# A change to a kernel

A Trainium2 kernel in raw Bass. Each change is traced through the code before it is run; then its result is given, and at the end why.

## The inputs

From the reference program:

~~~python
D_MODEL = 1024
BATCH = 1
SEQ = 256
DEPTH = 2
HEAD_DIM = 64
N_HEADS_TOTAL = D_MODEL // HEAD_DIM
N_HEADS_A = N_HEADS_TOTAL // 4
N_HEADS_B = N_HEADS_TOTAL // 4
N_HEADS_C = N_HEADS_TOTAL // 2
N_KV_C = N_HEADS_C // 4
N_IDX_HEADS = 4
IDX_DIM = HEAD_DIM
TOPK_MAX = 256
WINDOW = 128
BLOCK = 128
ROPE_THETA = 10000.0
NORM_EPS = 1e-6
MIX_WIDTH = N_HEADS_TOTAL * HEAD_DIM
D_FF = -(-8 * D_MODEL // (3 * 256)) * 256
_COLS = (N_HEADS_A * HEAD_DIM, HEAD_DIM, HEAD_DIM,
         N_IDX_HEADS * IDX_DIM, IDX_DIM, N_IDX_HEADS,
         N_HEADS_B * HEAD_DIM, N_HEADS_B * HEAD_DIM, N_HEADS_B * HEAD_DIM,
         N_HEADS_C * HEAD_DIM, N_KV_C * HEAD_DIM, N_KV_C * HEAD_DIM)
IN_COLS = sum(_COLS)
CTX_LEN = 256
GRID_W = 64
EPS = 1e-6
A_HEADS = 4
A_QK = 128
A_V = 256
A_WIDTH = A_HEADS * A_V
A_CHUNK = 64
F_BIAS_LO = 3.0
F_BIAS_HI = 6.0
B_HEADS = 8
B_QK = 64
B_V = 128
B_WIDTH = B_HEADS * B_V
B_QBLOCK = 128
ROPE_AXIS_DIM = B_QK // 2
C_GROUPS = 4
N_BRANCH = 3
def setup_inputs(seed=0):
    out = dict(first_inputs(seed))
    for name, value in second_inputs(seed + 1).items():
        if name != "x":
            out[name + "_2"] = value
    return out
def setup_inputs(seed=0):
    import zlib
    import numpy as np
    out = dict(_drawn_inputs(seed))
    spreads = {}
    factors = {'ln1': 3.11,
     'ln2': 6.24,
     'qn_a': 8.0,
     'kn_a': 8.0,
     'qn_c': 8.0,
     'kn_c': 8.0,
     'sinks': 8.0,
     'g_out': 5.735,
     'norm_w_2': 8.0,
     'b_ada_2': 3.649,
     'a_norm_w_2': 8.0,
     'q_norm_w_2': 8.0,
     'k_norm_w_2': 8.0,
     'lambda_q1_2': 8.0,
     'lambda_k1_2': 8.0,
     'lambda_q2_2': 6.339,
     'lambda_k2_2': 8.0,
     'subln_w_2': 8.0}
    for name, (base, spread) in spreads.items():
        noise = np.random.default_rng([zlib.crc32(name.encode()), seed]).standard_normal(out[name].shape)
        drawn = base * np.exp(spread * noise) if base else spread * noise
        out[name] = jnp.asarray(drawn.astype(out[name].dtype))
    for name, factor in factors.items():
        out[name] = (out[name] * factor).astype(out[name].dtype)
    return out
~~~

## The kernel

This version passes the check below. Parts that the changes do not touch are left out, as marked.

~~~python
import numpy as np
import concourse.bass as bass
from concourse import mybir
from contextlib import ExitStack
P = 128
T = 256
D = 1024
KC = D // P
DEPTH = 2
D_FF = 2816
FC = D_FF // P
BEGUN = 1
BIG = 1.0e30
GONE = -3.0e38
TOPK = T // 4
PLACE = (0, 2, 1, 3)
EPS = 1e-6
UNIT = KC * P
V_UNITS, QK_UNITS, WO_UNITS, FF_UNITS, DOWN_UNITS = 4, 16, KC, 2 * FC, 3 * KC
FIRST_UNITS = V_UNITS + QK_UNITS + WO_UNITS + FF_UNITS + DOWN_UNITS
SECOND = [("ag", 2), ("aqk", 8), ("av", 8), ("az", 8), ("ao", 8), ("amerge", 16),
          ("bq", 8), ("bk", 8), ("bv", 8), ("bz", 8), ("cu", 8), ("bmerge", 16),
          ("cz", 8), ("cmerge", 16), ("out", 8)]
SECOND_UNITS = sum(n for _, n in SECOND)
MOD1, MOD2 = 48, 24
STRIP = P // 4
GROUP = 4 * 4 * P
LAYER_GROUPS = MOD1 * P // GROUP
FIRST_GROUPS = DEPTH * LAYER_GROUPS
GROUPS = FIRST_GROUPS + DEPTH * MOD2 * P // GROUP
STEPS = GROUPS * KC
LEAD = KC
BESIDE = LAYER_GROUPS
LAYER_STEPS = (2 + BESIDE) * KC, 3 * KC
BESIDE_HALVES = 2 * BESIDE * KC
BESIDE_FIRST = 2 * (LEAD + 2 * KC)
IN_UNITS = V_UNITS + QK_UNITS
VALUES, QUERY_C, QUERY_A = 4, 10, 14
KEYS = (3, 2)
SWAPPED = (8, 9)
GAIN_OF = {2: 8, 3: 7, **{QUERY_C + i: 3 for i in range(4)}, QUERY_A: 0, QUERY_A + 1: 0}
ROPES = ((0, 2), (2, 1), (3, 2), (6, 2), (8, 2), (10, 2))
TURNS = len(ROPES)
KEY_ROPES = {2: 1}
INDEX_KEYS = (2, 5)
HEADS = {"c0": (6, (3, 4), 1, 4, 0), "c1": (8, (4, 3), 2, 6, 64), "a": (10, (5, 2), 0, 0, 128),
         "b": (12, 14, 3, 2, 256)}
SCORED = [(g, n) for g in ("b", "c0", "c1", "a") for n in range(2)]
SOFT = SCORED[2:]
TILES = [("c0", 0), ("b", 0), ("c0", 1), ("b", 1), ("c1", 0), ("c1", 1), ("a", 0), ("a", 1)]
PARITY = {"c0": 0, "b": 1, "c1": 0, "a": 1}
QK_STEPS, TURN_STEPS = 8, 8
# ... lines 53 to 60 stand in the diff
def _places(sizes):
    at, out = 0, {}
    for name, n in sizes:
        out[name] = at
        at += n
    return out, at
CONST, COMMON_W = _places([("ident", P), ("ones", P), ("heads", P)])
FIRST_CONST, FIRST_W = _places([("rot", P), ("cos", T), ("sin", T), ("causal", 2 * T), ("strict", 2 * T),
                                ("band", 2 * T)])
SECOND_CONST, SECOND_W = _places([("axrot", P), ("axcos", T), ("axsin", T), ("lower", P), ("upper", P),
                                  ("dft", 6 * P)])
CONST.update({k: COMMON_W + v for k, v in [*FIRST_CONST.items(), *SECOND_CONST.items()]})
CONST_W = COMMON_W + max(FIRST_W, SECOND_W)
PAR1, PAR1_W = _places([("ln1", KC), ("ln2", KC), ("bmod", MOD1), ("gain", 9), ("gout", KC),
                        ("sinks", 8)])
PAR2, PAR2_W = _places([("norm", KC), ("bada", MOD2), ("bif", 1), ("anorm", KC), ("qn", 1),
                        ("kn", 1), ("subln", 1)])
def constants():
    f = np.float32
    first, second = np.zeros((P, COMMON_W + FIRST_W), f), np.zeros((P, COMMON_W + SECOND_W), f)
    r = np.arange(P)
    def put(name, a):
        c = second if name in SECOND_CONST else first
        c[:a.shape[0], CONST[name]:CONST[name] + a.shape[1]] = a
    put("ident", np.eye(P, dtype=f))
    put("ones", np.ones((P, P), f))
    put("heads", (r[:, None] // 64 == r[None, :] // 64).astype(f))
    def rotation(half):
        m = np.zeros((P, P), f)
        for o in range(P):
            if o % (2 * half) < half:
                m[o + half, o] = -1.0
            else:
                m[o - half, o] = 1.0
        return m
    put("rot", rotation(32))
    put("axrot", rotation(16))
    inv = (1.0 / (f(10000.0) ** (np.arange(0, 64, 2, dtype=f) / f(64)))).astype(f)
    ang = inv[r % 32][:, None] * np.arange(T, dtype=f)[None, :]
    put("cos", np.cos(ang))
    put("sin", np.sin(ang))
    inv = (f(10000.0) ** (-np.arange(0, 32, 2, dtype=f) / f(32))).astype(f)
    t = np.arange(T)
    pos = np.where((r % 64 < 32)[:, None], (t // 64)[None, :], (t % 64)[None, :]).astype(f)
    ang = inv[r % 16][:, None] * pos
    put("axcos", np.cos(ang))
    put("axsin", np.sin(ang))
    q = (np.arange(2)[None, :, None] * P + r[:, None, None])
    s = np.arange(T)[None, None, :]
    put("causal", np.where(s <= q, 0, -BIG).astype(f).reshape(P, 2 * T))
    put("strict", np.where(s < q, 0, -BIG).astype(f).reshape(P, 2 * T))
    put("band", np.where((s <= q) & (q - s < 128), 0, -BIG).astype(f).reshape(P, 2 * T))
    put("lower", np.where(r[:, None] <= r[None, :], 0, -BIG).astype(f))
    put("upper", np.where(r[:, None] >= r[None, :], 0, -BIG).astype(f))
    angle = lambda freq: 2 * np.pi * ((r[:, None] * freq[None, :]) % T) / T
    even, odd = np.arange(P, 0, -2), np.arange(P - 1, 0, -2)
    rows, more = angle(even), angle(odd)
    zero = np.ones((P, 1))
    tables = [np.cos(rows), zero, np.sin(rows[:, 1:]), np.cos(more), np.sin(more)]
    for o in range(2):
        cols = angle(2 * r + o)
        tables += [np.cos(cols), np.sin(cols)]
    put("dft", (np.concatenate(tables, 1) / 16).astype(f))
    return first, second[:, COMMON_W:]
def build(nc, stream, mods, consts, consts2, par1, par2, lam, ccols, xT, ctxT, outT):
    f32, f32r, bf16 = mybir.dt.float32, mybir.dt.float32r, mybir.dt.bfloat16
    ALU, ACT, AX = mybir.AluOpType, mybir.ActivationFunctionType, mybir.AxisListType
    PER = FIRST_UNITS
    ctx = ExitStack()
    def sb(name, shape, dt=f32):
        return ctx.enter_context(nc.sbuf_tensor(name, shape, dt))
    def sem(name):
        return ctx.enter_context(nc.semaphore(name))
    C = sb("C", [P, CONST_W])
    XX = sb("XX", [P, KC, 2 * T])
    with nc.sbuf_tensor("ARF", [P, 16416], f32) as ARF:
        pass
    AR = sb("AR", [P, 16416], f32r)
    WH = sb("WH", [P, 4, KC, P], f32r)
    WL = sb("WL", [P, 4, KC, P], f32r)
    RAW = sb("RAW", [P, 4, KC // 2, P])
    P1 = sb("P1", [P, DEPTH, PAR1_W])
    P2 = sb("P2", [P, DEPTH, PAR2_W])
    CC = sb("CC", [P, 3, KC])
    CA = sb("CA", [P, 3, KC])
    CT = sb("CT", [P, 2, 3, KC])
    M1 = sb("M1", [P, DEPTH, MOD1])
    A1 = sb("A1", [P, DEPTH, 2, KC])
    M2 = sb("M2", [P, DEPTH, MOD2, 2])
    A2 = sb("A2", [P, DEPTH, KC, 2])
    COL = sb("COL", [P, 64])
    EPSC = sb("EPSC", [P, 2])
    UC = sb("UC", [P, 8, 4])
    LM = sb("LM", [P, 2 * DEPTH + 2 * DEPTH])
    LR = sb("LR", [P, 2, DEPTH])
    BC = sb("BC", [P, 2, 8])
    QN = sb("QN", [P, 3, 64])
    QV2 = M1[:, :, :].rearrange("p a b -> p (a b)")[:, 0:64]
    OC = P1[:, :, :].rearrange("p a b -> p (a b)")[:, 0:16 * KC].rearrange("p (i a b) -> p i a b", i=4, a=KC)
    with nc.sbuf_tensor("WORK", [P, 22528], f32) as WORK:
        pass
    WR = sb("WR", [P, 22528], f32r)
    def const(name, n=P):
        return C[:, CONST[name]:CONST[name] + n]
    ident, ones, heads = const("ident"), const("ones"), const("heads")
    X = XX[:, :, T:2 * T]
    H1 = AR[:, 0:2 * KC * T].rearrange("p (s k t) -> p s k t", s=2, k=KC)
    HID = AR[:, 2 * KC * T:2 * KC * T + 2 * FC * T].rearrange("p (s k t) -> p s k t", s=2, k=FC)
    OS = AR[:, 2 * KC * T:4 * KC * T].rearrange("p (s k t) -> p s k t", s=2, k=KC)
    def work(at, *shape, of=WORK):
        n = int(np.prod(shape))
        v = of[:, at:at + n]
        names = "abcd"[:len(shape)]
        if len(shape) > 1:
            v = v.rearrange(f"p ({' '.join(names)}) -> p {' '.join(names)}",
                            **{names[i]: shape[i] for i in range(len(shape))})
        return v
    F = work(0, QK_UNITS, T)
    V = work(4096, 2, 512)
    OT = work(5120, 2, 16, 64)
    VK, YK = work(5120, 3, T), work(5888, 3, T)
    SM = work(7168, 2, 4, T)
    PR = work(9216, 2, 4, T)
    SQK, SQQ = work(9216, 3, T), work(9984, 6, T)
    PT = work(11264, 2, 3, 4, P)
    RO, SN = work(11520, 2, 2, T), work(12544, 2, 2, T)
    WK = work(14336, 2, T)
    SQO = [work(at, T) for at in (14848, 14848 + T, 0, T)]
    PRX = [XX[:, 4 * n:4 * n + 4, 0:T] for n in range(2)]
# ... lines 190 to 196 stand in the diff
    MT = work(20992, 16, STRIP)
    CW = work(21504, KC, STRIP)
    RS = work(20480, 2, T)
    SQ = work(7168, KC, T)
    NX = work(9216, KC, T)
    STK = work(15360, 4, T)
    OSUM, OMS, OV, OY = (work(20480 + 32 * i, 2, 16) for i in range(4))
    BAND, IDB, SELB = (work(at, n).bitcast(bf16) for at, n in ((21760, T), (22016, STRIP * 2), (22080, T)))
    BAND, SELB = (x.rearrange("p (n t) -> p n t", n=2) for x in (BAND, SELB))
    QRS, QV = work(22336, 2, 3, 4), work(22360, 2, 3, 4)
    TOP = work(22384, 2, 8)
    H2 = AR[:, 0:8192].rearrange("p (s k t) -> p s k t", s=2, k=KC)
    Y2 = AR[:, 8192:16384].rearrange("p (s k t) -> p s k t", s=2, k=KC)
    YB = work(0, KC, 2 * T)
    KB = work(4096, KC, 2 * T)
    V2 = work(8192, 4, D)
    ACC = work(12288, KC, 2 * T)
    SQ2 = work(12288, KC, 2 * T)
    GT = work(12288, 2 * T)
    GI, GF, CF = work(12800, 2, 2 * T), work(13824, 2, 2 * T), work(14848, 2, 2 * T)
    QKH, QKL = (work(4096 * i, KC, 2 * T, of=WR) for i in range(2))
    VH = AR[:, 8192:8192 + 16 * (T + 2)].rearrange("p (b h c) -> p b h c", b=4, h=4)
    VL = AR[:, 12320:16416].rearrange("p (b h c) -> p b h c", b=4, h=4)
    HT = work(0, 4, 4, 2 * P)
    EBF, EBL = (work(8192, 2, 10, P, of=x) for x in (WORK, WR))
    CM, TG = work(8192, 2, 2 * T), work(10752, 2, 2 * T)
    G = work(12288, KC, 2 * T)
    CMX = work(16384, 2, 2 * T, of=WR)
    NMS, NMD = (work(17408 + 1024 * i, 2, 2 * T) for i in range(2))
    EBH = work(19456, 2, 10, P, of=WR)
    WASTE = work(10752, 4, 2 * P)
    EC, DEN = work(22272, 8, 4), work(22304, 4)
    MSQ, RSQ, VSQ = (work(22308 + 16 * i, 4, 4) for i in range(3))
    PICK = work(22402, 4, of=WR)
    NX2, RS2 = work(16384, KC, 2 * T), work(20480, 2, 2 * T)
    SG, SZ = work(20480, 2, 2 * T), work(21504, 2, 2 * T)
    SQB, RB = work(16384, 2, 2 * T), work(17408, 2, 2 * T)
    TC, TS = work(18432, 2, T), work(18944, 2, T)
    PB, WT = work(19456, 2, 2, 2 * T), work(21504, 2, 4, P)
    YS = work(21504, 2, 2 * T)
    FOLD, SINES = work(17408, 4, T), work(18432, 4, 2, P)
    VP = work(19456, 2, 2 * T)
    SZ2 = work(12288, KC, 2 * T, of=ARF)
    SQH = work(16384, 2, 2 * T)
    LAM, LT = work(11264, DEPTH, 4, 64), work(11776, 2, DEPTH, 64)
    PS = ctx.enter_context(nc.psum_tensor("PS", [P, 8, 512], f32))
    consts_in, consts2_in = sem("consts_in"), sem("consts2_in")
    c_in, common_in, x_in, later_in = sem("c_in"), sem("common_in"), sem("x_in"), sem("later_in")
    raw_full = [sem(f"raw_full{i}") for i in range(4)]
    hi_done = sem("hi_done")
    lo_done = [sem("lo_done_dve"), sem("lo_done_pool")]
    unit_done = sem("unit_done")
    bank_read = [sem(f"bank_read{i}") for i in range(4)]
    mod_full = [sem(f"mod_full{i}") for i in range(4)]
    raw_far = [sem(f"lead_full_then_raw_far{h}") for h in range(4)]
    lead_full = raw_far + [sem(f"lead_full{h}") for h in range(8, 2 * LEAD)]
    mod_used, group_read, mods_ready = (sem(n) for n in ("mod_used", "group_read", "mods_ready"))
    dve_chain, act_chain = sem("dve_chain"), sem("act_chain")
    cexp, cact = sem("cexp"), sem("cact")
    sq_done, sum_done, rstd_done = sem("sq_done"), sem("sum_done"), sem("rstd_done")
    sq_added, ctx_sq, ctx_added = sem("sq_added"), sem("ctx_sq"), sem("ctx_added")
    nx_done, nhi_done, norm_done = sem("nx_done"), sem("nhi_done"), sem("norm_done")
    ms_done, mr_done, rx_done, k_normed = sem("ms_done"), sem("mr_done"), sem("rx_done"), sem("k_normed")
    stats_done, qs_read, qs_done, band_done, sel_done = (
        sem(n) for n in ("stats_done", "qs_read", "qs_done", "band_done", "sel_done"))
    index_done, index_read, stick_read = sem("index_done"), sem("index_read"), sem("stick_read")
    sticks, c_spread = sem("sticks"), sem("c_spread")
    mod_read = sem("mod_read")
    rot_done, cosd, rot_read = sem("rot_done"), sem("cosd"), sem("rot_read")
    rope_done = sem("rope_done")
    scores, masked, exped = sem("scores"), sem("masked"), sem("exped")
    turned, pt_ready, pv_done, o_read = sem("turned"), sem("pt_ready"), sem("pv_done"), sem("o_read")
    o_summed = sem("o_summed")
    bl, bq = sem("bl"), sem("bq")
    osum, ors, o_scaled, o_turned, ohi, olo = (sem(n) for n in ("osum", "ors", "o_scaled", "o_turned", "ohi", "olo"))
    ffsig, ffhi, ff_done = sem("ffsig"), sem("ffhi"), sem("ff_done")
    out_done = sem("out_done")
    lam_r, lam_e, swapped = sem("lam_r"), sem("lam_e"), sem("swapped")
    gprep, gdve, gexp, gturn, uc_done = (sem(n) for n in ("gprep", "gdve", "gexp", "gturn", "uc_done"))
    st_done, nm_full, nms = (sem(n) for n in ("st_done", "nm_full", "nms"))
    qk_hi, v_hi, cm_hi, cm_done = (sem(n) for n in ("qk_hi", "v_hi", "cm_hi", "cm_done"))
    ehi, elo, heads_sq, heads_rs, heads_normed, heads_turned = (
        sem(n) for n in ("ehi", "elo", "heads_sq", "heads_rs", "heads_normed", "heads_turned"))
    nmd, decayed, weighted, num_done, post_done = (sem(n) for n in ("nmd", "decayed", "weighted", "num_done", "post_done"))
    q2_read, q2_root, swap_read, prx = (sem(n) for n in ("q2_read", "q2_root", "swap_read", "prx"))
    sq2, sum2, var2, root2, on2, ot2 = (sem(n) for n in ("sq2", "sum2", "var2", "root2", "on2", "ot2"))
    o_sig = sem("o_sig")
    sig_done, gated, yhi, y_done = (sem(n) for n in ("sig_done", "gated", "yhi", "y_done"))
    c_copied, acc_done, ahi, a_done = (sem(n) for n in ("c_copied", "acc_done", "ahi", "a_done"))
    pms, prs, pscaled, prot, pcos, psin, p_done = (
        sem(n) for n in ("pms", "prs", "pscaled", "prot", "pcos", "psin", "p_done"))
    s2, mx2, ex2, w2, t2, wt2, pv2, ob2 = (sem(n) for n in ("s2", "mx2", "ex2", "w2", "t2", "wt2", "pv2", "ob2"))
    f1, f1_read, f2, f2_read, f_copied = (sem(n) for n in ("f1", "f1_read", "f2", "f2_read", "f_copied"))
    block = ctx.enter_context(nc.Block())
    total = DEPTH * PER + DEPTH * SECOND_UNITS
    class Chain:
        def __init__(self, eng, s):
            self.eng, self.s, self.n = eng, s, 0
        def __call__(self, ins):
            ins.then_inc(self.s, 1)
            self.n += 1
        def wait(self):
            self.eng.wait_ge(self.s, self.n)
    def earlier(u):
        layer = (FIRST_UNITS - DOWN_UNITS + KC) // 4
        done = min(u // FIRST_UNITS, DEPTH)
        return done * layer + (u - done * FIRST_UNITS) // 4
    def evicted(eng, u):
        eng.wait_ge(bank_read[u % 4], earlier(u) + 1)
    INDEX = PS[:, 5:7, :].rearrange("p a (b t) -> p (a b) t", b=2)
    def banks(n):
        return PS[:, 2 * n:2 * n + 2, :].rearrange("p a (b t) -> p (a b) t", b=2)
    def exchange(u):
        return u < DEPTH * PER and u % PER in SWAPPED
    def prepared(n):
        return n - sum(1 for l in range(DEPTH) for x in SWAPPED if l * PER + x < n)
# ... lines 313 to 319 stand in the diff
        skipped = (u - prepared(u)) // 2
        if not widened(u):
            return u // 2 + 1 - skipped - (WIDE_TURNS if u >= WIDE_END else 0)
        turn = (u - WIDE_FROM) // 4 + 1
        return 1 + turn if u % 4 >= 2 else WIDE_FROM // 2 - skipped + turn
    def raw_wait(eng, u, half, units_on=0):
        eng.wait_ge(raw_signal(u, half), 16 * raw_uses(u) + (4 if widened(u) else 8) * units_on)
    def order(group):
        return group if group < LAYER_GROUPS else group - BESIDE
    def by_head(x):
        return x.rearrange("p (a b) -> p b a", a=2)
    def looped(eng, base, count, step, body):
        with eng.Fori(0, count // step) as i:
            for j in range(step):
                body(i, j)
    def stages(l):
        at, out = DEPTH * FIRST_UNITS + l * SECOND_UNITS, {}
        for name, n in SECOND:
            out[name] = at
            at += n
        return out
    def cover(d, c, l):
        low = 2 * l
        if d == 0:
            return [(max(c, low), 4)]
        found = {0: [(0, 1), (2, 4)], 1: [(0, 4)], 2: [(2, 3)], 3: [(2, 4)]}[c]
        return [(max(a, low), b) for a, b in found if b > low]
    def beyond(d, c, l):
        out = []
        for a, b in cover(d, c, l):
            if a <= c < b:
                out += [(a, c), (c + 1, b)]
            else:
                out.append((a, b))
        return [(a, b) for a, b in out if a < b]
    def tiles(l):
        return [(h, n) for h in range(8) for n in range(2 * l, 4)]
    def tile_base(l):
        return 32 * l
    def parts(l):
        return range(l, 2)
    def block_pairs(l):
        return range(2 * l, 4, 2)
    def pair_bank(e, a, l):
        return 0 if e == 7 and a == 2 and l == 0 else 4
    def pairs_past(e, a, l):
        return 16 * l + (2 - l) * e + (a // 2 - l)
    def per_head(l):
        return 4 - 2 * l
    def unit_cuts(l):
        return [(0, KC)] if l else [(0, 3), (3, 6), (6, KC)]
    def pieces(f, l):
        parts, last = unit_cuts(l), 8 * per_head(l) - 1
        if f < 0:
            return [(0, p) for p in range(len(parts))]
        begun = {1 + (x - 1) * last // 7: x for x in range(1, 8)}
        return [(begun[f - p], p) for p in range(len(parts)) if f - p in begun]
    def ended(f, l):
        return [x for x, p in pieces(f, l) if p == len(unit_cuts(l)) - 1]
    def ended_since(f, steps, l):
        return ended(f - steps, l) if f >= steps else []
    def fourier_items(l):
        return [(p, y) for p in parts(l) for y in range(4)], 8 * l, 8 + 16 * l
    def summed(i, l):
        h, r = divmod(i - 3, per_head(l))
        return [h - 1] if r == 0 and h >= 1 else []
    def turned_to(h):
        return (4, 6, 7, 5)[h % 4]
    def cells(d, l):
        return {x: n for n, x in enumerate((c, a) for c in range(4) for y, z in cover(d, c, l) for a in range(y, z))}
    def score_at(c, a, l):
        if l:
            return c * 2 * P + (a - 2) * P
        return c * 4 * P + a * P if c < 2 else (c + 2) * 2 * P + (a - 2) * P
    def score_runs(d, l):
        runs = []
        for (c, a), n in cells(d, l).items():
            at = score_at(c, a, l)
            if runs and runs[-1][1] + runs[-1][2] * P == at:
                runs[-1][2] += 1
# ... lines 400 to 403 left out
    def second_pe(pe, feature_unit, token_pair, units_begun):
        def layer(l):
# ... lines 406 to 460 left out
            def numerator(e, first):
# ... lines 462 to 466 left out
                elif past:
                    pe.wait_ge(post_done, past)
                for a in range(first, first + 2):
                    bank = pair_bank(e, first, l) + a - first
                    from_ = [c for c in range(4) if (c, a) in at]
                    for i, c in enumerate(from_):
                        begin, end = i == 0, i == len(from_) - 1
# ... lines 474 to 476 left out
                        last = pe.matmul(PS[:, bank, 0:T + 2], low, VH[:, c, h, :], start=False, stop=end)
# ... lines 478 to 603 left out
            def piece(x, begin, end):
# ... lines 605 to 611 left out
                for k in range(begin, end):
# ... lines 613 to 615 left out
                if end == KC:
# ... lines 617 to 677 left out
    def second_pool(pool, lows, first):
# ... lines 679 to 688 left out
        for l in range(DEPTH):
            st = stages(l)
            lows(first, st["bq"] + 4)
            for x in range(8):
                lows(st["bq"] + x + 4, st["bq"] + x + 5)
                cosine(l, x)
            for x in range(8):
                lows(st["bk"] + x + 4, st["bk"] + x + 5)
# ... lines 697 to 701 left out
        lows(first, total)
    def second_act(act, done, next_high, high_half, exponentials, sigmoids, gate_functions, inverse_root, chain, root, squared):
        def layer(l):
# ... lines 705 to 707 left out
            root(RS2[:, 1, :], PS[:, 6, :], 1.0 / D, rstd_done)
# ... lines 709 to 733 left out
            def halves(b):
                def body(j):
# ... lines 736 to 739 left out
                    elif j % 2:
# ... lines 741 to 1004 left out
    def second_dve(dve, done, next_low, refine, chain, refined, squares_added):
        def layer(l):
# ... lines 1007 to 1009 left out
            refined(RS2[:, 1, :], RS2[:, 0, :], PS[:, 6, :], 1.0 / D)
# ... lines 1011 to 1178 left out
            def lows(name, count=8):
                b = st[name]
                looped(dve, b, count, 4, lambda i, j: next_low(b, i, j))
# ... lines 1182 to 1365 left out
            for i, (p, y) in enumerate(items):
                dve.wait_ge(f_copied, copied + len(items) + i + 1)
                bank = PS[:, 4 + i % 4, :].rearrange("p (o t) -> p o t", o=2)
                rows = YB[:, 2 * y:2 * y + 2, p * T:(p + 1) * T]
                cosines, sines = (x.rearrange("p o (a b) -> p o a b", a=2)
                                  for x in (bank[:, :, 0:P], SINES[:, i % 4, :, :]))
                after = rows[:, :, P:T].rearrange("p o (b a) -> p o a b", a=2)
                until = rows[:, :, 1:P + 1][:, :, ::-1].rearrange("p o (b a) -> p o a b", a=2)
                chain(dve.tensor_tensor(after, cosines, sines, ALU.add))
                dve.tensor_copy(rows[:, :, 0:1], bank[:, :, P:P + 1])
                chain.wait()
                dve.tensor_tensor(until, cosines, sines, ALU.subtract).then_inc(f2_read, 1)
            dve.wait_ge(f2_read, past + len(items))
            z_gate("cz", 2)
            def acc_low(k):
                dve.wait_ge(ahi, l * KC + k + 1)
                dve.tensor_tensor(H2[:, 1, k, t0:], ACC[:, k, t0:], H2[:, 0, k, t0:].bitcast(f32),
                                  ALU.subtract).then_inc(a_done, 1)
            merge("cmerge", 2, acc_low)
            b = st["out"]
            def residual(i, j, squares=False):
                bank, k = (b + j) % 4, 4 * i + j
                if squares and k >= 2:
                    squares_added(idx + 1, k - 1, SQ2[:, 0, :], SQ2[:, k - 1, :])
                done(b, i, j)
                for p in parts(l):
                    x = XX[:, bass.ds(4 * i + j, 1), p * T:(p + 1) * T]
                    ins = dve.scalar_tensor_tensor(x, PS[:, bank:bank + 1, p * T - t0:(p + 1) * T - t0],
                                                   M2[:, l, bass.ds(4 * i + (16 + j), 1), 1 - p], x, ALU.mult, ALU.add)
                ins.then_inc(bank_read[bank], 1)
                next_low(b, i, j)
            if l == DEPTH - 1:
                for i in range(2):
                    for j in range(4):
                        residual(i, j)
            else:
                for i in range(2):
                    for j in range(4):
                        residual(i, j, True)
        dve.wait_ge(consts2_in, 16)
        for l in range(DEPTH):
            layer(l)
    def finish(sp):
        for k in range(KC):
            u = stages(DEPTH - 1)["out"] + k
            sp.wait_ge(bank_read[u % 4], earlier(u) + 1)
        sp.dma_start(outT, X).then_inc(out_done, 16)
        sp.wait_ge(out_done, 16)
    @block.sync
    def _(sp):
        def modulation(s):
            for half in range(2):
                modulation_half(2 * s + half)
        def modulation_half(h):
            half = mods[h // 2, :, 2 * (h % 2):2 * (h % 2) + 2, :]
            beside = h - BESIDE_FIRST
            if 2 * LEAD <= h and beside < 4:
                sp.wait_ge(mod_used, h - 3)
            elif 4 <= beside < BESIDE_HALVES + 4:
                sp.wait_ge(mod_read, beside - 3)
            elif beside >= 0:
                sp.wait_ge(mod_used, h - BESIDE_HALVES - 3)
            if 4 <= h < 2 * LEAD:
                sp.dma_start(LEADING[h], half).then_inc(lead_full[h - 4], 16)
            else:
                sp.dma_start(GRING[:, h % 4, :, :], half).then_inc(mod_full[h % 4], 16)
        def unit(v, i=0):
            for half in range(2):
                g = 2 * v + half
                if g >= 4:
                    behind = 3 if WIDE_FROM + 2 <= v < WIDE_END + 2 or exchange(v - 2) else 1
                    sp.wait_ge(lo_done[half], 4 * i + prepared(v - behind))
                cut = slice(half * KC // 2, (half + 1) * KC // 2)
                sp.dma_start(raw(v, half), stream[4 * i + v, :, cut, :]).then_inc(raw_signal(v, half), 16)
        def units(first, end):
            with sp.Fori(0, (end - first) // 4) as i:
                for j in range(4):
                    unit(first + j, i)
        def halves_behind(l, v):
            first = 0 if l == 0 else KC * (2 + BESIDE)
# ... lines 1446 to 1455 stand in the diff
            halves = [2 * (LEAD + first + x) + half for x in steps for half in range(2)]
            return halves + [BESIDE_FIRST + n + 4 for n, at in enumerate(BESIDE_AT) if l * PER + v == ff + at + 9]
        sp.dma_start(CC[:, :, :], ccols).then_inc(c_in, 16)
        for s in range(2):
            modulation(s)
        sp.dma_start(C[:, 0:COMMON_W], consts[:, 0:COMMON_W]).then_inc(common_in, 16)
        sp.dma_start(X, xT).then_inc(x_in, 16)
        sp.dma_start(P1[:, :, :], par1).then_inc(common_in, 16)
        for s in range(2, LEAD - 2):
            modulation(s)
        for v in range(2):
            unit(v)
        for s in range(LEAD - 2, LEAD):
            modulation(s)
        for l in range(DEPTH):
            for v in range(PER):
                if (l or v >= 4) and v not in SWAPPED:
                    unit(l * PER + v)
                for h in halves_behind(l, v):
                    modulation_half(h)
                if l == 0 and v == 1:
                    for x in (2, 3):
                        unit(x)
                    sp.dma_start(C[:, COMMON_W:COMMON_W + FIRST_W], consts[:, COMMON_W:]).then_inc(consts_in, 16)
                if l == 0 and v == IN_UNITS + WO_UNITS + 1:
                    sp.dma_start(P2[:, :, :], par2).then_inc(later_in, 16)
                if l == DEPTH - 1 and v == IN_UNITS + WO_UNITS + 8:
                    sp.wait_ge(turned, 8 * DEPTH)
                    sp.dma_start(XX[:, :, 0:T], ctxT).then_inc(later_in, 16)
                    sp.wait_ge(pv_done, 8 * DEPTH)
                    sp.dma_start(LAM, lam).then_inc(later_in, 16)
        u = DEPTH * PER
        units(u, total)
        finish(sp)
    @block.gpsimd
    def _(pool):
        def cosine(l, r):
            at, chunks = ROPES[r]
            if r in KEY_ROPES:
                pool.wait_ge(k_normed, 2 * l + KEY_ROPES[r])
            else:
                for u in range(at, at + chunks):
                    evicted(pool, l * PER + (u if u < VALUES else u + V_UNITS))
            if r == 0 and l == 0:
                pool.wait_ge(consts_in, 16)
            if r >= 2:
                pool.wait_ge(rope_done, TURNS * l + r - 1)
            cos = const("cos", T)[:, None, :].broadcast_to([P, chunks, T])
            pool.tensor_tensor(RO[:, r % 2, 0:chunks, :], F[:, at:at + chunks, :], cos, ALU.mult).then_inc(cosd, 1)
        cut = slice(KC // 2, KC)
        def low(u, i=0):
            pool.wait_ge(hi_done, 8 * i + (2 * prepared(u) + 2))
            pool.tensor_tensor(WL[:, u % 4, cut, :], raw(u, 1),
                               WH[:, u % 4, cut, :].bitcast(f32), ALU.subtract).then_inc(lo_done[1], 1)
        def lows(first, end):
            rounds = (end - first) // 4
            if rounds:
                with pool.Fori(0, rounds) as i:
                    for u in range(first, first + 4):
                        low(u, i)
            for u in range(first + 4 * rounds, end):
                low(u)
        def hidden(l, first):
            with pool.Fori(0, FF_UNITS // 4) as i:
                for j in range(4):
                    low(first + j, i)
                    if j % 2:
                        pool.wait_ge(ffhi, 2 * i + (l * FC + j // 2 + 1))
                        chunk = bass.ds(2 * i + j // 2, 1)
                        pool.tensor_tensor(HID[:, 1, chunk, :], GATE[:, 2:3, :], HID[:, 0, chunk, :].bitcast(f32),
                                           ALU.subtract).then_inc(ff_done, 1)
        first = 0
        for l in range(DEPTH):
            base, end = l * PER, l * PER + IN_UNITS + 4
            lows(first, base + 4)
            for x in range(IN_UNITS):
                if x + 4 not in SWAPPED:
                    low(base + x + 4)
                for r, after in enumerate((1, 4, 11, 13, 15, 17)):
                    if x == after:
                        cosine(l, r)
            if l == DEPTH - 1:
                pool.wait_ge(o_read, 8 * DEPTH)
                pool.dma_start(C[:, COMMON_W:COMMON_W + SECOND_W], consts2).then_inc(consts2_in, 16)
            lows(end, end + WO_UNITS)
            hidden(l, end + WO_UNITS)
            first = end + WO_UNITS + FF_UNITS
        second_pool(pool, lows, first)
    @block.tensor
    def _(pe):
        def modulate(s):
            group, k = s // KC, s % KC
            if k == 0 and group:
                pe.wait_ge(group_read, order(group))
                if group == FIRST_GROUPS:
                    pe.wait_ge(cact, 3)
            for half in range(2):
                h = 2 * s + half
                if 4 <= h < 2 * LEAD:
                    pe.wait_ge(lead_full[h - 4], 16)
                else:
                    pe.wait_ge(mod_full[h % 4], 16 * (h // 4 + 1 if h < 4 else h // 4 + 2 - LEAD // 2))
                ring = LEADING[h] if h < 2 * LEAD else GRING[:, h % 4, :, :]
                for x in range(2):
                    at = (2 * half + x) * STRIP
                    if group < FIRST_GROUPS:
                        still = CA[:, 0, k:k + 1].broadcast_to([P, STRIP])
                    else:
                        still = CW[:, k, :]
                    last = pe.matmul(PS[at:at + STRIP, 7, :], still, ring[:, x, :],
                                     start=(k == 0), stop=(k == KC - 1))
                last.then_inc(mod_used, 1)
        def unit_wait(base, i, j):
            u = base + j
            for half in range(2):
                pe.wait_ge(lo_done[half], 4 * i + prepared(u + 1))
            if u >= 4:
                pe.wait_ge(bank_read[u % 4], i + earlier(u))
            return u
        def feature_unit(base, i, j, moving, n, ready=None, bank=None):
            u = unit_wait(base, i, j)
            for k in range(KC):
                if ready is not None:
                    pe.wait_ge(ready[0], ready[1] + k + 1)
                out = PS[:, u % 4 if bank is None else bank, 0:n]
                pe.matmul(out, WH[:, u % 4, k, :], moving[:, 0, k, :], start=(k == 0), stop=False)
                pe.matmul(out, WH[:, u % 4, k, :], moving[:, 1, k, :], start=False, stop=False)
                last = pe.matmul(out, WL[:, u % 4, k, :], moving[:, 0, k, :], start=False, stop=(k == KC - 1))
            last.then_inc(unit_done, 1)
        def units_begun(group, index, between=None):
            for u, moving, n in group:
                unit_wait(u, 0, 0)
            for k in range(KC):
                pe.wait_ge(nhi_done, index * KC + k + 1)
                for u, moving, n in group:
                    out = PS[:, u % 4, 0:n]
                    pe.matmul(out, WH[:, u % 4, k, :], moving[:, 0, k, :], start=(k == 0), stop=False)
                    pe.matmul(out, WL[:, u % 4, k, :], moving[:, 0, k, :], start=False, stop=False)
            for x, (u, moving, n) in enumerate(group):
                for k in range(KC):
                    if x == 0:
                        pe.wait_ge(norm_done, index * KC + k + 1)
                    last = pe.matmul(PS[:, u % 4, 0:n], WH[:, u % 4, k, :], moving[:, 1, k, :], start=False,
                                     stop=(k == KC - 1))
                last.then_inc(unit_done, 1)
                if x == 0 and between is not None:
                    between()
        def token_pair(base, i, j, still, first, end, ready=None, only=None):
            u, half = base + j, (end - first) // 2
            blocks = range(end - first) if only is None else [only]
            for part in range(2):
                pe.wait_ge(lo_done[part], 4 * i + prepared(u + 2))
            for x in (u, u + 1):
                if x >= 4:
                    pe.wait_ge(bank_read[x % 4], i + earlier(x))
            for b in blocks:
                at = (b % half) * 2 * P
                out = PS[:, (u + b // half) % 4, at:at + 2 * P].rearrange("p (a c) -> p a c", a=2)
                cut = slice((first + b) * P, (first + b + 1) * P)
                both = slice(u % 4, u % 4 + 2)
                for k in range(KC):
                    if ready is not None:
                        pe.wait_ge(ready[0], ready[1] + k + 1)
                    pe.matmul(out, still[:, 0, k, cut], WH[:, both, k, :], start=(k == 0), stop=False)
                    pe.matmul(out, still[:, 0, k, cut], WL[:, both, k, :], start=False, stop=False)
                    last = pe.matmul(out, still[:, 1, k, cut], WH[:, both, k, :], start=False,
                                     stop=(k == KC - 1))
            if end - first - 1 in blocks:
# ... lines 1624 to 1639 left out
        def first_layer(l):
            base = l * PER
# ... lines 1642 to 1724 left out
            for x in range(IN_UNITS):
                if x in (VALUES, VALUES + 2):
                    token_pair(base, 0, x, H1, 0, 2)
                elif x == 0:
                    units_begun([(base + y, H1, T) for y in range(BEGINNING[l])], 2 * l)
                elif x in SWAPPED:
                    swap_window(x)
                elif x >= BEGINNING[l] and not VALUES < x < VALUES + 4:
# ... lines 1733 to 1758 left out
            def score(i):
# ... lines 1760 to 1765 left out
                elif i < 4:
# ... lines 1767 to 1842 left out
            looped(pe, b, WO_UNITS, 4, lambda i, j: feature_unit(b, i, j, OS, T, (olo, l * KC)))
# ... lines 1844 to 1852 left out
            b2, at = b + WO_UNITS, at + NORM_STEPS
            for j in range(2 * FF_STEPS):
                if j == 0:
                    units_begun([(b2 + y, H1, T) for y in range(3)], 2 * l + 1)
                elif j > 2:
# ... lines 1858 to 1871 left out
    def _(act):
# ... lines 1873 to 1918 left out
        def norm(l, half):
# ... lines 1920 to 1923 left out
            root(RS[:, 1, :], PS[:, 6, 0:T], 1.0 / D, rstd_done)
# ... lines 1925 to 1935 left out
        def first_layer(l):
            base = l * PER
# ... lines 1938 to 1944 left out
            for x in range(IN_UNITS):
# ... lines 1946 to 1950 left out
                elif x in GAIN_OF:
# ... lines 1952 to 1958 left out
                elif x in SWAPPED:
# ... lines 1960 to 2052 left out
            b = base + IN_UNITS
# ... lines 2054 to 2063 left out
            b2 = b + WO_UNITS
# ... lines 2065 to 2101 left out
    def _(dve):
# ... lines 2103 to 2141 left out
        def norm(l, half):
            dve.wait_ge(rstd_done, 2 * l + half + 1)
            refined(RS[:, 1, :], RS[:, 0, :], PS[:, 6, 0:T], 1.0 / D)
# ... lines 2145 to 2175 left out
        def scales(l, first, end):
            for half in range(2):
                s = 24 * half + KC
                if first <= s and s + KC <= end:
# ... lines 2180 to 2223 left out
        def first_layer(l):
            base = l * PER
# ... lines 2226 to 2291 left out
            for x in range(IN_UNITS):
# ... lines 2293 to 2349 left out
            def end(name, n):
# ... lines 2351 to 2378 left out
            end("c0", 0)
            begin("c1", 0)
            highest()
            end("c0", 1)
# ... lines 2383 to 2387 left out
            end("c1", 0)
            heads_sum(1)
            begin("a", 0)
            end("c1", 1)
# ... lines 2392 to 2394 left out
            end("a", 0)
            heads_sum(4)
            end("a", 1)
# ... lines 2398 to 2426 left out
            b = base + IN_UNITS
# ... lines 2428 to 2435 left out
            b2 = first = b + WO_UNITS
# ... lines 2437 to 2516 left out
def _weights(a):
    total = DEPTH * (FIRST_UNITS + SECOND_UNITS)
# ... lines 2519 to 2525 left out
    for l in range(DEPTH):
# ... lines 2527 to 2531 left out
        put(np.concatenate([np.zeros((D, len(SWAPPED) * P), np.float32), qc, qa, qb, kb], 1))
        put(a["w_o"][l])
        both = np.stack([a["w_gate"][l].reshape(D, FC, P), a["w_up"][l].reshape(D, FC, P)], 2)
        put(both.reshape(D, 2 * D_FF))
# ... lines 2536 to 2541 left out
    for l in range(DEPTH):
# ... lines 2543 to 2545 left out
        g = np.zeros((D, 2 * P), np.float32)
# ... lines 2547 to 2549 left out
        put(np.stack([aq.reshape(D, 4, P), ak.reshape(D, 4, P)], 2).reshape(D, D))
# ... lines 2551 to 2553 left out
        def pairs(i, out):
            m = mg[:, i * D:(i + 1) * D].reshape(D, KC, P)
            put(np.stack([m, out.reshape(D, KC, P)], 2).reshape(D, 2 * D))
# ... lines 2557 to 2562 left out
        at_pair = np.arange(D).reshape(4, P, 2).transpose(0, 2, 1).reshape(-1)
# ... lines 2564 to 2569 left out
def _modulations(a):
# ... lines 2571 to 2573 left out
    rows = np.ascontiguousarray(a["w_mod"][1].T).reshape(BESIDE * KC, 2, P, D).transpose(0, 2, 1, 3)
# ... lines 2575 to 2579 left out
def _parameters(a):
    p1 = np.zeros((P, DEPTH, PAR1_W), np.float32)
    p2 = np.zeros((P, DEPTH, PAR2_W), np.float32)
    def put(dst, places, l, name, v):
        dst[:, l, places[name]:places[name] + v.shape[1]] = v
# ... lines 2585 to 2613 left out
def kernel(**inputs):
# ... lines 2615 to 2624 left out
    return r.results[0]["outT"].transpose(1, 0, 2).reshape(D, T).T[None]
~~~

## The check

Each version is built for the chip and then run in the instruction-level simulator with its race detector on. The run must end, and the outputs must be finite and agree with the reference within bounds. A version can fail by a data race, a semaphore race, a deadlock, NaN or inf, wrong values, a read of memory that it has not written, or a refusal by the build. The simulator fills memory that was never written with NaN and refuses most reads of bytes that still belong to an earlier tile. The race detector takes semaphore waits and drains, with what follows from them, as order. Queue order serves between TensorE's matmuls and transposes, except in the row-tile case below; on another engine it does not order a compute instruction's write after an earlier compute instruction's read, whatever the distance. It also counts as data races, when nothing orders them, two engines on one PSUM bank and 32-partition quadrant, reads included; two matmuls from different row tiles of one tiling mode into one bank and quadrant; and two Pool instructions in which different Q7 cores both read or both write the same 16 partitions, the cores being counted from each operand's start partition. A wait on an engine's compute instruction covers its earlier compute instructions. Most reads of SBUF or PSUM bytes last written under another tensor's name are refused, padding included.

## Change 1, to the kernel above

~~~diff
--- before.py
+++ after.py
@@ -53,8 +53,9 @@
 BEGINNING = (2, 3)
 NORM_STEPS, WAITING_STEPS = 2, 3
 FF_STEPS = KC
-WIDE_FROM, WIDE_TURNS = IN_UNITS + WO_UNITS + 4, (FIRST_UNITS - IN_UNITS - WO_UNITS) // 4
-WIDE_END = FIRST_UNITS + 4
+WIDE_FROM, WIDE_END = 4, FIRST_UNITS + IN_UNITS + WO_UNITS + 4
+WIDE_TURNS = (WIDE_END - WIDE_FROM) // 4
+FAR_FROM, FAR_END = IN_UNITS + WO_UNITS, FIRST_UNITS + 12
 IN_FF = 30
 BESIDE_AT = [3 + n * 41 // IN_FF for n in range(IN_FF)] + [
     FF_UNITS + n * 18 // (BESIDE_HALVES - IN_FF) for n in range(BESIDE_HALVES - IN_FF)]
@@ -190,7 +191,8 @@
     GATE = work(15360, 4, T)
     GRING = work(16384, 4, 2, 4 * P)
     GFLAT = work(16384, 4, D)
-    RAWS = [RAW[:, g, :, :] for g in range(4)] + [work(2 * D + g * 4 * P, KC // 2, P) for g in range(4)]
+    FAR = [work(2 * D + g * 4 * P, KC // 2, P) for g in range(4)]
+    BESIDE_H1 = [work(8192 + g * 4 * P, KC // 2, P, of=ARF) for g in range(4)]
     CB, UNREAD = work(0, D), work(D, D)
     LEADING = [GRING[:, h, :, :] for h in range(4)] + [
         work(at, 2, 4 * P) for at in (*range(0, 7168, 1024), *range(11264, 16384, 1024))]
@@ -313,7 +315,10 @@
     def widened(u):
         return WIDE_FROM <= u < WIDE_END
     def raw(u, half):
-        return RAWS[(2 * u + half) % (8 if widened(u) else 4)]
+        g = (2 * u + half) % 4
+        if not widened(u) or u % 4 < 2:
+            return RAW[:, g, :, :]
+        return (FAR if FAR_FROM <= u < FAR_END else BESIDE_H1)[g]
     def raw_signal(u, half):
         return (raw_far if widened(u) and u % 4 >= 2 else raw_full)[(2 * u + half) % 4]
     def raw_uses(u):
@@ -1446,10 +1451,10 @@
             ff, spent = IN_UNITS + WO_UNITS, QK_STEPS + TURN_STEPS
             steps = []
             if v < IN_UNITS + 5:
-                places = (0, 0, 5, 7, 13, 15, IN_UNITS + 3, IN_UNITS + 3) if l else (
-                    5, 7, 9, 11, 13, 15, IN_UNITS + 3, IN_UNITS + 3)
+                places = (0, 0, 7, 9, 15, 17, IN_UNITS + 4, IN_UNITS + 4) if l else (
+                    7, 10, 11, 13, 15, 17, IN_UNITS + 4, IN_UNITS + 4)
                 steps = [x for x, at in enumerate(places) if v == at and at]
-            elif v == IN_UNITS + 5:
+            elif v == IN_UNITS + 7:
                 steps = list(range(QK_STEPS, spent + NORM_STEPS))
             elif l:
                 steps = [x for x in range(spent + NORM_STEPS, LAYER_STEPS[1]) if v == ff + 2 * (x - spent) - 1]
~~~

### Trace

1. The diff by hunk.
 - Constants: `WIDE_FROM` 32→4 and `WIDE_END` 100→128 (96+20+8+4). `WIDE_TURNS` 17→31. New `FAR_FROM` = 28 and `FAR_END` = 108.
 - Buffers: `RAWS` goes. `FAR` is WORK 2048..4096 (four of 512). `BESIDE_H1` is ARF 8192..10240.
 - `raw()`: slots 0 and 1 of every four units stay in RAW. Widened units with `u % 4 >= 2` take FAR or BESIDE_H1, by u.
 - `halves_behind`: modulation halves are placed at later v, the last group at v = 27 instead of 25.

2. Semaphore counts, since units 8 and 9 now lie inside the widened range.
 - raw_full[0] receives units 0, 2, 4, 12, 16 and so on. `raw_uses(4)` = 2-0+1 = 3, and two uses came before it. `raw_uses(12)` = 2-1+3 = 4, which matches with unit 8 skipped.
 - u = 108: 2-2+27 = 27. The real count is 2+27-2 = 27.
 - u = 128, past the range: 64+1-2-31 = 32. The real count is 2+31-2+1 = 32.
 - raw_far starts with one lead increment, and `1 + turn` gives 2 for unit 6. The counts close.

3. Does SP overwrite a slot too early?
 - v = 4 has behind 1: `prepared(3)` covers unit 2, the previous user of RAW 0/1.
 - v = 6 fills a new BESIDE_H1 slot. v = 10 has behind 3: `prepared(7)` covers unit 6.
 - v = 12 waits for `prepared(9)`, which covers units through 7, so unit 4 is read.
 - v = 128 and 129 still have behind 3, covering 124 and 125. v = 130 has behind 1, covering 128.
 - Every refill waits for the low of the previous user, so this closes.

4. What else lies at ARF 8192..10240? H1 is AR 0..4096, OS 4096..8192, HID 4096..15360. BESIDE_H1 is thus HID s=0 chunks 16..21 (slots 0..2) and s=1 chunks 0 and 1 (slot 3). Layer 0 units 6..27 come before any HID write. Unit 110 is loaded after the low of unit 107, hence after the down units through 95 have read HID. Each read of a raw slot is under ARF, the name under which the DMA wrote it.

5. Does Pool write HID[:,1,0] over a slot it has just read? In layer 1, `low(127)` reads BESIDE_H1[3]. `hidden` then runs low(128) and low(129), waits `ffhi` for chunk 0, and writes HID s=1 chunk 0 at 9728. Program order on Pool does not order that write after the read for the detector. A path would have to go through lo_done of 127, or of a later low, and back. `units_begun` for 124..126 waits only for `prepared(127)`, so unit_done of 125 does not give it. Hi of 129 rests on unit 125 and on an SP load that waits for `prepared(126)`. The ScalarE line that increments ffhi is left out; it may come after a later unit. The question stays open as a possible race.

6. `raw()` chooses by the u given, while loops pass a static u and an iteration. Is the choice constant across every loop?
 - Pool: `lows(end, end + WO_UNITS)` in layer 0 has end = 0+20+4 = 24, so `lows(24, 32)`. `rounds` = 2, under `pool.Fori(0, rounds)` with u in 24..27 and `low(u, i)`.
 - The operand is `raw(u, 1)`, with no i in it.
 - i = 0, u = 26: 26 < 28, so BESIDE_H1[1], which holds unit 26. Correct.
 - i = 1, u = 26 stands for unit 30. The wait is `hi_done` ≥ 8 + 2·prepared(26) + 2, that is, unit 30. The operand is still BESIDE_H1[1].
 - SP is unrolled over layer 0: `unit(l * PER + v)` with v = 30 writes `raw(30, half)`. 28 ≤ 30 < 108, so it goes to FAR[0] and FAR[1].
 - So unit 30's bytes are in WORK 2048..3072, and Pool reads BESIDE_H1[1], where unit 26's half still lies. Units 31 and 27 stand the same way, with slot 3.
 The passing code had `WIDE_FROM` = 32, exactly at the end of this loop. `FAR_FROM` = 28 falls inside it.

7. Do the other loops cross a boundary? Layer 0 `hidden` starts at 32 and covers 32..75, all FAR. `lows(76, 100)` is all FAR. Layer 1's input units are unrolled, so `FAR_END` = 108 is safe for Pool. Layer 1's `lows(120, 128)` is all BESIDE_H1, and `hidden` from 128 is all RAW. The only crossing on Pool is 24..31 of layer 0.

8. What does the stale read do? Nothing refuses it: those bytes were written by unit 26's DMA under ARF, are finite, and no DMA writes them then. Waits are by count and are met, so nothing hangs. WL for unit 30, k = 4..7, becomes raw26 minus WH30. The PE adds WH·hi, WH·lo and WL·hi, so those rows act approximately as unit 26's weights (of w_o) in place of w_gate. If the ScalarE high, whose lines are left out, also uses a static u, WH carries unit 26 as well. Units 30 and 31 are the gate and up columns of hidden chunk 1: 128 of 2816 features over half of D, wrong in layer 0. The error then enters X and everything after it.

9. Could that crossing also race? In layer 0 iteration 1, Pool reads BESIDE_H1[3] for unit 31 and later writes HID s=1 chunk 0: the same open question as in step 5, since 28..30 are begun together there too. The FAR writes of unit 30 are followed by unit 34, which waits for `prepared(31)`; raw_far is waited for by count before any high.

10. Modulation halves: the ring waits stay (`mod_used`, `mod_read`), and the later v follow the two units by which SP now runs ahead. The group at v = 27 comes before the first FF unit. No printed line shows a cycle, though the PE's placement of the steps is only partly printed.

11. Weighing. The mismatch of step 6 happens on every schedule: SP puts units 30 and 31 in FAR while Pool's second round reads units 26 and 27 from BESIDE_H1. It yields finite, wrong weights in a feed-forward chunk. The Pool write after its own read (steps 5 and 9) is possible but rests on lines left out. The forecast is a run that ends, with finite output outside the bounds; a data race report is the second possibility.

Verdict before the run: it gives wrong values (chance of passing: 4 in 100).

### Result

The version failed with a data race.

~~~text
RaceCondition: Single-core race (core 0)
WRITE(AR) without proper synchronization with prior op READ(ARF) which is Pool instruction #41, but this WRITE is only synchronized with Pool instructions through #40.
Prior Instruction I-1261 :  PL TensorTensor wait:S[hi_done]>=R[Pool_tmp_1258] out=[dt.float32r@WL_set+3584:[[4096, 128], [1, 512]]] in=[dt.float32@ARF_set+9728:[[16416, 128], [1, 512]], dt.float32@WH_set+3584:[[4096, 128], [1, 512]]] op=AluOpType.subtract  update:S[lo_done_pool]++1
Current Instruction I-1284 :  PL TensorTensor out=[dt.float32r@AR_set:R[Pool_tmp_1297][[16416, 128], [1, 256]]] in=[dt.float32@WORK_set+15872:[[22528, 128], [1, 256]], dt.float32@AR_set:R[Pool_tmp_1291][[16416, 128], [1, 256]]] op=AluOpType.subtract  update:S[ff_done]++1
~~~

## Trying a fix

Steps 5 and 9 found it: I-1261 is Pool's slot 3 read at `ARF` 9728, I-1284 Pool's `HID` s=1 write there. The slots must leave the first `HID` s=1 chunks; step 6's stale units 30 and 31 need `FAR_FROM` at the loop's end, 32.

~~~diff
--- before.py
+++ after.py
@@ -56,5 +56,5 @@
 WIDE_FROM, WIDE_END = 4, FIRST_UNITS + IN_UNITS + WO_UNITS + 4
 WIDE_TURNS = (WIDE_END - WIDE_FROM) // 4
-FAR_FROM, FAR_END = IN_UNITS + WO_UNITS, FIRST_UNITS + 12
+FAR_FROM, FAR_END = IN_UNITS + WO_UNITS + 4, FIRST_UNITS + 12
 IN_FF = 30
 BESIDE_AT = [3 + n * 41 // IN_FF for n in range(IN_FF)] + [
@@ -193,5 +193,5 @@
     GFLAT = work(16384, 4, D)
     FAR = [work(2 * D + g * 4 * P, KC // 2, P) for g in range(4)]
-    BESIDE_H1 = [work(8192 + g * 4 * P, KC // 2, P, of=ARF) for g in range(4)]
+    BESIDE_H1 = [work(14336 + g * 4 * P, KC // 2, P, of=ARF) for g in range(4)]
     CB, UNREAD = work(0, D), work(D, D)
     LEADING = [GRING[:, h, :, :] for h in range(4)] + [
~~~

Slots 0 and 1 now meet only `HID` s=1 chunks 18 to 21, written many units after the last slot read, with PE waits between. Slots 2 and 3 lie past `HID` and end at 16384 of 16416. With `FAR_FROM` at 32, Pool's loop 24 to 31 reads one buffer throughout. Remaining risks are the early `raw_far` increments, the moved modulation halves and loops in left-out lines; a pass is likelier than not. Chance of passing: 77 in 100.

The patched version passed the check.

In the patched run the detector reported no race and the values agreed. The patch cures both faults: slot 3 leaves the bytes that `hidden` first writes, and each static u selects one buffer in both rounds. No wait is added; units 30 and 31 give up FAR. Only slot 3 had lain on the first `HID` s=1 chunks. "Now meet only" holds for the first layers alone: in the second layers, whose units start at 192, `Y2`, `VL` and `SZ2` also lie over the new slots. "Reads one buffer throughout" is false: 24, 25, 28 and 29 use RAW. Neither hunk ran alone; nothing ran on a chip.

## Why change 1 failed

The rule, from the check: queue order on Pool does not order a compute instruction's write after an earlier compute instruction's read. Before the change, units 31 and 127 lay in RAW, clear of HID. By the Trainium skill's GPSIMD page, a core finishes its share of one instruction before starting the next, so this same-partition pair alone looks harmless on a chip. The stale read is not: WL of units 30 and 31 would be wrong there too (not run).

The trace in hindsight. Step 6 found the line and step 9 named the very pair, but step 11 put "finite output outside the bounds" first. The failure there was to leave the order open: step 5 says "The question stays open as a possible race", supposing that `ffhi` might come after a later unit. Step 5 had itself counted that `units_begun` for 124..126 covers only `prepared(127)`, so the low of 127, and in layer 0 of 31, is not covered by the units that make chunk 0. No printed wait in `hidden` before its first HID write covers it either: besides `ffhi` there are only the `hi_done` waits of the two lows in between, and for layer 1's second one, unit 129, step 5 found an SP load that waits only for `prepared(126)`. A race is raised when the write executes, while values are compared only after the run, so a race with no printed closing wait outranked the wrong values. Step 4's "units 6..27 come before any HID write" overlooked unit 31's read through the static u. Step 4 is also one unit off for unit 110: behind 3 gives `prepared(107)`, which covers the low of unit 106, not 107; this did not cause the failure. Its list also leaves out `Y2` and `VH`, which the second layers put over the same bytes. Step 7's "all FAR" and "all BESIDE_H1" are true only of units with `u % 4 >= 2`; the others use RAW. The counts of steps 2 and 3 hold. The patched version's pass does not show the wrong values by themselves, since no run got past the race with the stale read still in place.

To carry over. When a buffer choice comes to depend on a unit number, check every `Fori` body traced with a static u for rounds that cross the boundary, and then what that engine next writes over the slot. On any engine but TensorE, a compute instruction's write after the same engine's earlier compute instruction's read of those bytes needs a wait or a drain that orders it for the detector, and its report comes before any comparison of values.
